# A change to a kernel

A Trainium2 kernel in Tile. Each change is traced through the code before it is run; then its result is given, and at the end why.

## The inputs

From the reference program:

~~~python
D_MODEL = 2048
BATCH = 1
SEQ = 256
DEPTH = 2
N_EVEN = (DEPTH + 1) // 2
N_ODD = DEPTH // 2
DN_ALPHA = (2.0 * DEPTH) ** 0.25
DN_BETA = (8.0 * DEPTH) ** -0.25
LN_EPS = 1e-5
CS_BLOCK = 128
POOL_WIDTH = D_MODEL // 2
POOL_WINDOWS = (2, 4, 8, 16)
POOL_GROUPS = len(POOL_WINDOWS)
POOL_GROUP_DIM = POOL_WIDTH // POOL_GROUPS
SB_HEADS = 8
SB_HEAD_DIM = (D_MODEL - POOL_WIDTH) // SB_HEADS
SB_WIDTH = SB_HEADS * SB_HEAD_DIM
SB_BLOCK = 128
EVEN_IN = POOL_WIDTH + 3 * SB_WIDTH
EVEN_MIX = POOL_WIDTH + SB_WIDTH
SGU_WIDTH = D_MODEL
SGU_GROUPS = 8
SGU_GROUP_DIM = SGU_WIDTH // SGU_GROUPS
SGU_CHUNK = 128
ODD_IN = 2 * SGU_WIDTH
FFN_DIM = 5632
N_EXPERTS = 8
TOP_K = 2
EXPERT_DIM = 1408
kernel_name = 'hybrid_pool_stickbreak_sgu_moe_deepnorm'
_first_inputs = setup_inputs
_narrow_inputs = setup_inputs
~~~

The reference program's inputs, by name, type and shape:

~~~text
x: float32 [1, 256, 2048]
even_w_in: float32 [1, 2048, 4096]
even_pool_w: float32 [1, 4, 256, 256]
even_pool_scale: float32 [1, 1024]
even_w_out: float32 [1, 2048, 2048]
even_ln1_g: float32 [1, 2048]
even_ln1_b: float32 [1, 2048]
even_ffn_w_gu: float32 [1, 2048, 11264]
even_ffn_w_down: float32 [1, 5632, 2048]
even_ln2_g: float32 [1, 2048]
even_ln2_b: float32 [1, 2048]
odd_w_in: float32 [1, 2048, 4096]
odd_sgu_ln_g: float32 [1, 2048]
odd_sgu_ln_b: float32 [1, 2048]
odd_sgu_w: float32 [1, 8, 128, 128]
odd_sgu_b: float32 [1, 8, 128]
odd_w_out: float32 [1, 2048, 2048]
odd_ln1_g: float32 [1, 2048]
odd_ln1_b: float32 [1, 2048]
odd_router: float32 [1, 2048, 8]
odd_moe_w_gu: float32 [1, 8, 2048, 2816]
odd_moe_w_down: float32 [1, 8, 1408, 2048]
odd_ln2_g: float32 [1, 2048]
odd_ln2_b: float32 [1, 2048]
~~~

## The kernel

This version passes the check below. Parts that the changes do not touch are left out, as marked.

~~~python
import math
from contextlib import ExitStack
import numpy as np
import concourse.bass as bass
import concourse.tile as tile
from concourse import mybir
F32 = mybir.dt.float32
F32R = mybir.dt.float32r
BF16 = mybir.dt.bfloat16
I32 = mybir.dt.int32
AF = mybir.ActivationFunctionType
ALU = mybir.AluOpType
AX = mybir.AxisListType
P = 128
D = 2048
KC = D // P
NT = 2
CB = 512
NCB = D // CB
WINDOWS = (2, 4, 8, 16)
NEXP = 8
FF_BLOCKS = 5632 // CB
EXP_W = (512, 512, 384)
EXP_KC = 1408 // P
ALPHA = 4.0 ** 0.25
# ... lines 26 to 40 stand in the diff
    i = np.arange(P)
    c[:, C_IDENT:C_IDENT + P] = np.eye(P)
    c[:, C_NSUF:C_NSUF + P] = np.where(i[:, None] >= i[None, :], -1.0, 0.0)
    c[:, C_NONE:C_NONE + P] = -1.0
    c[:, C_NEG:C_NEG + P] = np.where(i[:, None] >= i[None, :], -1e30, 0.0)
    c[:, C_LT:C_LT + P] = i[:, None] < i[None, :]
    c[:, C_ONE:C_ONE + P] = 1.0
    c[:, C_IOTA1:C_IOTA1 + P] = i[None, :] + 1
    c[:, C_IOTA8:C_IOTA8 + NEXP] = np.arange(NEXP)[None, :] - NEXP
    pos = np.arange(2 * P)
    for g, w in enumerate(WINDOWS):
        cnt = np.minimum(pos + 1, w).astype(np.float32)
        s, t = pos[:, None], pos[None, :]
        m = np.where((s <= t) & (s > t - w), np.float32(1.0) / cnt[None, :], np.float32(0.0))
        m = (m - np.eye(2 * P, dtype=np.float32)).astype(np.float32)
        o = C_BAND + g * 384
# ... lines 57 to 59 left out
class Trunk:
    def __init__(self, ctx, tc, i, out):
        self.ctx, self.tc, self.nc, self.i, self.out = ctx, tc, tc.nc, i, out
    def pool(self, name, bufs=1, side=None, space=None):
        kw = {} if space is None else {"space": space}
        return self.tc.tile_pool(name=name, bufs=bufs, side=side, **kw)
    def acc(self):
        return self.pacc.tile([P, CB], F32, tag="acc", name="acc")
    def ps(self):
# ... lines 69 to 98 stand in the diff
    def transpose4(self, src, n=4):
        ps = self.ps()
        for j in range(n):
            self.nc.tensor.transpose(ps[:, j * P:(j + 1) * P], src[:, j * P:(j + 1) * P], self.ident)
        return ps
    def load_gb(self, g, b, units=False):
        res = []
        for v in (g, b):
            if units:
                ts = [self.unit("gb", F32, [P, D // 2]) for _ in range(2)]
                for k, u in enumerate(ts):
                    self.nc.sync.dma_start(u, v[k * (D // 2):(k + 1) * (D // 2)].partition_broadcast(P))
                res.append([ts[n // 2][:, (n % 2) * CB:(n % 2 + 1) * CB] for n in range(NCB)])
            else:
                r = self.praw.tile([P, D], F32, tag="raw", name="gb")
                self.nc.sync.dma_start(r, v.partition_broadcast(P))
                res.append([r[:, n * CB:(n + 1) * CB] for n in range(NCB)])
        return res
    def stats_tile(self):
        return self.psm.tile([P, NCB, 6], F32, tag="stats", name="stats", bufs=4)
    def rstd(self, stats):
        nc, s = self.nc, self.psm
        mv = s.tile([P, 2], F32, tag="mv", name="mv", bufs=4)
        nc.vector.bn_aggr(mv, stats)
        v = s.tile([P, 1], F32, tag="lnv", name="lnv", bufs=4)
        y = s.tile([P, 1], F32, tag="lny", name="lny", bufs=4)
        q = s.tile([P, 1], F32, tag="lnq", name="lnq", bufs=4)
        nc.vector.tensor_scalar(v, mv[:, 1:2], EPS, None, ALU.add)
        nc.vector.tensor_scalar(y.bitcast(I32), v.bitcast(I32), -0.5, RSQRT_MAGIC, ALU.mult, ALU.add)
        for _ in range(3):
            nc.vector.scalar_tensor_tensor(q, y, v, y, ALU.mult, ALU.mult)
# ... lines 130 to 135 stand in the diff
        v.scalar_tensor_tensor(x if out is None else out, x, rstd, B, ALU.mult, ALU.add)
    def add_stats(self, t, n, acc, stats, first):
        nc = self.nc
        hs = self.h[t][:, n * CB:(n + 1) * CB]
        if first:
            nc.vector.scalar_tensor_tensor(hs, hs, ALPHA, acc, ALU.mult, ALU.add)
        else:
# ... lines 143 to 160 stand in the diff
            xh, xl = xT[t, k // 8]
            return xh[:, k % 8, :], xl[:, k % 8, :]
        return lhs
# ... lines 164 to 196 stand in the diff
                    for t in range(NT):
                        v[t] = self.unit("v", F32, [P, 1024])
                if 2 <= n < 6:
# ... lines 200 to 207 stand in the diff
                        tok = pa.tile([P, CB], F32, tag="tok", name="tok", bufs=2)
                        nc.scalar.mul(tok, acc, 1.0 / math.sqrt(P) if n % 2 == 0 else 1.0)
                        ps = self.transpose4(tok).rearrange("p (c t) -> p c t", c=4)
                        nc.vector.tensor_copy(qk[n][:, :, t * P:(t + 1) * P], ps)
                    else:
                        p = pa.tile([P, CB], F32, tag="p", name="p", bufs=3)
                        nc.scalar.copy(p, acc)
# ... lines 215 to 219 left out
        def mlhs(k, t):
# ... lines 221 to 223 left out
    def attention(self, half, qT, kT, v):
        nc, pa = self.nc, self.pa
        if self.mixA is None:
            self.mixA = {t: (self.unit("mAh"), self.unit("mAl")) for t in range(NT)}
        W = 3 * P
        for hl in range(4):
            head = half * 4 + hl
            Z = self.ps()
            mm = nc.tensor.matmul
            mm(Z[:, 0:256], kT[:, hl, 0:P], qT[:, hl, :], start=True, stop=False, skip_group_check=True)
            mm(Z[:, 256:W], kT[:, hl, P:], qT[:, hl, P:], start=False, stop=False, skip_group_check=True)
            mm(Z[:, 0:P], self.identb, self.negm, start=False, stop=False, skip_group_check=True)
            mm(Z[:, 256:W], self.identb, self.negm, start=False, stop=False, skip_group_check=True)
            L = pa.tile([P, W], F32, tag="attL", name="attL", bufs=2)
            nc.scalar.activation(L, Z[:, :W], AF.Abs)
# ... lines 239 to 246 stand in the diff
            hs = slice(head * P, (head + 1) * P)
            mm(O[:, 0:256], v[0][:, hs], a[:, 0:256], start=True, stop=False, skip_group_check=True)
            mm(O[:, P:256], v[1][:, hs], a[:, 256:W], start=False, stop=True, skip_group_check=True)
            for t in range(NT):
                hi, lo = self.mixA[t]
                self.split_evac(O[:, t * P:(t + 1) * P], hi[:, head, :], lo[:, head, :])
    def pool_mixer(self, n, t):
        nc, pa = self.nc, self.pa
        mm = nc.tensor.matmul
        if self.mixP is None:
            self.mixP = {}
        if t not in self.mixP:
            self.mixP[t] = (self.unit("mPh"), self.unit("mPl"))
        hi, lo = self.mixP[t]
        for gl in range(2):
            g = n * 2 + gl
            bo = g * 384
            ps = self.ps()
            for c in range(2):
                cs = slice(gl * 256 + c * P, gl * 256 + (c + 1) * P)
# ... lines 267 to 269 left out
                else:
                    mm(o, self.p[0][:, cs], self.band[:, bo + P:bo + 256], start=c == 0, stop=False,
                       skip_group_check=True)
                    mm(o, self.p[1][:, cs], self.band[:, bo + 256:bo + 384], start=False, stop=True,
                       skip_group_check=True)
# ... lines 275 to 277 left out
            for d in range(2):
                for c in range(2):
                    mm(y[:, d * P:(d + 1) * P], self.poolw[:, g, c, d * P:(d + 1) * P], dT[:, c, :],
                       start=d == 0 and c == 0, stop=c == 1, skip_group_check=True)
            for d in range(2):
# ... lines 283 to 286 left out
                nc.vector.scalar_tensor_tensor(lo[:, ch, :], ys, sc, hi[:, ch, :].bitcast(F32),
                                               ALU.mult, ALU.subtract)
    def out_proj(self, w, lhs, g, b):
        stats = [self.stats_tile() for _ in range(NT)]
        for n in range(NCB):
            groups = [(*self.load_split(w[n, kg], 4, CB), 4) for kg in range(4)]
            if n == NCB - 1:
                G, B = self.load_gb(g, b)
            for t in range(NT):
# ... lines 296 to 302 stand in the diff
        with self.pool("ffn", side="right") as pf:
            def gate_up(j):
                accs = {}
                hT = {}
                for u in range(2):
                    groups = [(*self.load_split(i["even_ffn_gu"][j, u, kg], 4, CB), 4) for kg in range(4)]
                    for t in range(NT):
                        accs[u, t] = self.block(groups, lhs, t)
                        if u == 1:
                            hT[t] = self.swiglu(pf, accs[0, t], accs[1, t], CB, 4, "f")
                return hT
            def down(j, hT, last):
                groups = [(*self.load_split(i["even_ffn_down"][j, n], 4, CB), 4) for n in range(NCB)]
                order = [(t, n) for t in range(NT) for n in range(NCB)] if last else \
                        [(t, n) for n in range(NCB) for t in range(NT)]
                G = B = None
                if last:
                    G, B = self.load_gb(i["even_ln2_g"], i["even_ln2_b"])
                for t, n in order:
                    acc = self.block([groups[n]], lambda k, t: (hT[t][0][:, k, :], hT[t][1][:, k, :]), t)
                    self.add_stats(t, n, acc, stats[t] if last else None, j == 0)
                return G, B
# ... lines 325 to 330 stand in the diff
            G, B = down(FF_BLOCKS - 1, prev, True)
# ... lines 332 to 338 stand in the diff
        hi = pf.tile([P, 4, P], F32R, tag="hTh", name="hTh", bufs=4)
        lo = pf.tile([P, 4, P], F32R, tag="hTl", name="hTl", bufs=4)
# ... lines 341 to 347 stand in the diff
        with self.pool("sgu", side="right") as pg:
            wT = pg.tile([P, 8, P], F32, tag="sguw", name="sguw", bufs=1)
            bB = pg.tile([P, 8, P], F32, tag="sgub", name="sgub", bufs=1)
            v = {(t, hf): pg.tile([P, 1024], F32, tag="sguv", name="sguv", bufs=4)
                 for t in range(NT) for hf in range(2)}
            mT = {}
            stats = [self.stats_tile() for _ in range(NT)]
            G = B = None
            for n in range(8):
                groups = [(*self.load_split(i["odd_w_in"][n, kg], 4, CB), 4) for kg in range(4)]
                if n == 1:
                    nc.sync.dma_start(wT, i["odd_sgu_w"].rearrange("p (g t) -> p g t", g=8))
# ... lines 360 to 365 stand in the diff
                    acc = self.block(groups, lhs, t)
                    if n < 4:
                        vs = v[t, n // 2][:, (n % 2) * CB:(n % 2 + 1) * CB]
                        nc.scalar.activation(vs, acc, AF.Gelu_apprx_tanh)
                        nc.vector.bn_stats(stats[t][:, n, :], vs)
                        if n == 3:
                            mean, rstd = self.rstd(stats[t])
                            for q in range(4):
                                vs = v[t, q // 2][:, (q % 2) * CB:(q % 2 + 1) * CB]
                                self.ln_apply(vs, mean, rstd, G[q], B[q])
                                ps = self.ps()
                                for j in range(4):
                                    c = q * 4 + j
                                    nc.tensor.matmul(ps[:, j * P:(j + 1) * P],
                                                     v[t, q // 2][:, (c % 8) * P:(c % 8 + 1) * P],
                                                     wT[:, c // 2, :], start=True, stop=True)
                                if q % 2 == 0:
                                    mT[t, q // 2] = self.unit("mT", F32)
                                nc.vector.tensor_tensor(
                                    mT[t, q // 2][:, (q % 2) * 4:(q % 2) * 4 + 4, :].rearrange(
                                        "p (g c) t -> p g c t", c=2),
                                    ps.rearrange("p (g c t) -> p g c t", g=2, c=2),
                                    bB[:, q * 2:q * 2 + 2, :].unsqueeze(2).to_broadcast([P, 2, 2, P]),
                                    ALU.add)
                    else:
                        q = n - 4
# ... lines 392 to 398 stand in the diff
                            mix[t, q // 2] = (self.unit("mxh"), self.unit("mxl"))
                        hi, lo = mix[t, q // 2]
                        self.split_evac(m, hi[:, cs, :], lo[:, cs, :])
        return self.lhs_of(mix)
    def moe(self, stats, G, B):
        nc, tc, i = self.nc, self.tc, self.i
        with self.pool("moe", side="right") as pm:
            self.pm = pm
            router = pm.tile([P, KC, NEXP], F32, tag="router", name="router", bufs=1)
            nc.sync.dma_start(router, i["odd_router"].rearrange("p (k e) -> p k e", k=KC))
# ... lines 409 to 438 stand in the diff
                if t == 1:
                    mm(pp[:, :NEXP], self.c[:, C_ONE:C_ONE + P], sel[0], start=False, stop=True)
                pos1[t] = pm.tile([P, NEXP], F32, tag="pos1", name="pos1", bufs=2)
                nc.vector.scalar_tensor_tensor(pos1[t], pp[:, :NEXP], 1.0, sel[t], ALU.add, ALU.mult)
            cnt = self.ps()
            mm(cnt[:, :NEXP], self.c[:, C_ONE:C_ONE + P], sel[0], start=True, stop=False)
            mm(cnt[:, :NEXP], self.c[:, C_ONE:C_ONE + P], sel[1], start=False, stop=True)
# ... lines 446 to 492 stand in the diff
        def small(tag, w=NEXP):
            return s.tile([P, w], F32, tag=tag, name=tag, bufs=2)
        logits = small("logits")
        vec.tensor_copy(logits, lg[:, :NEXP])
        m8 = small("m8")
        vec.max(m8, logits)
        eq = small("eq")
        i8 = self.c[:, C_IOTA8:C_IOTA8 + NEXP]
        idx = small("idx", 1)
        ohs = []
        for r in range(2):
            if r == 0:
                vec.tensor_scalar(eq, logits, m8[:, 0:1], None, ALU.is_equal)
# ... lines 506 to 510 left out
            vec.tensor_scalar(oh, i8, idx, None, ALU.is_equal)
            ohs.append(oh)
# ... lines 513 to 515 left out
        vec.tensor_tensor(ex, m8[:, 1:2], m8[:, 0:1], ALU.subtract)
        nc.scalar.activation(ex, ex, AF.Exp)
        vec.tensor_scalar(w1, ex, 1.0, None, ALU.add)
        vec.reciprocal(w1, w1)
        vec.tensor_tensor(w2, ex, w1, ALU.mult)
        sel = small("sel")
        gates = small("gates")
        vec.tensor_tensor(sel, ohs[0], ohs[1], ALU.add)
# ... lines 524 to 570 stand in the diff
            for u in range(2):
                groups = []
                for kg in range(4):
                    if b < 2:
                        src = i["odd_moe_gu"][e, b * 2 + u, kg]
                    else:
                        src = i["odd_moe_gu2"][e, u, kg]
                    groups.append((*self.load_split(src, 4, w), 4))
# ... lines 579 to 587 stand in the diff
            groups = []
            for kg, kc in enumerate((4, 4, 3)):
                src = i["odd_moe_down"][e, n][:, kg * 4 * CB:kg * 4 * CB + kc * CB]
# ... lines 591 to 597 stand in the diff
                ps = self.ps()
# ... lines 599 to 620 stand in the diff
        for t in range(NT):
            nc.sync.dma_start(self.h[t], i["x"][t * P:(t + 1) * P, :])
# ... lines 623 to 634 stand in the diff
    with ExitStack() as ctx:
        Trunk(ctx, tc, i, out).build()
def pack_cols(w, cols, kgroups, width):
    kc = w.shape[0] // (P * kgroups)
    v = np.stack([w[:, c:c + width] for c in cols])
    v = v.reshape(len(cols), kgroups, kc, P, width)
    return np.ascontiguousarray(v.transpose(0, 1, 3, 2, 4)).reshape(len(cols), kgroups, P, kc * width)
def layouts(x, even_w_in, even_pool_w, even_pool_scale, even_w_out, even_ln1_g, even_ln1_b,
            even_ffn_w_gu, even_ffn_w_down, even_ln2_g, even_ln2_b,
            odd_w_in, odd_sgu_ln_g, odd_sgu_ln_b, odd_sgu_w, odd_sgu_b, odd_w_out,
            odd_ln1_g, odd_ln1_b, odd_router, odd_moe_w_gu, odd_moe_w_down,
            odd_ln2_g, odd_ln2_b):
    a = {}
    x2 = np.ascontiguousarray(x[0])
# ... lines 649 to 653 left out
    a["even_w_in"] = pack_cols(even_w_in[0], cols, 4, CB)
    a["even_pool_w"] = np.ascontiguousarray(
        even_pool_w[0].reshape(4, 2, P, 256).transpose(2, 0, 1, 3)).reshape(P, 4 * 2 * 256)
    a["even_pool_scale"] = np.ascontiguousarray(even_pool_scale[0].reshape(8, P).T)
    wo = pack_cols(even_w_out[0], range(0, D, CB), 4, CB)
    a["even_w_out"] = np.ascontiguousarray(wo[:, [2, 3, 0, 1]])
    for n, v in (("even_ln1_g", even_ln1_g), ("even_ln1_b", even_ln1_b), ("even_ln2_g", even_ln2_g),
                 ("even_ln2_b", even_ln2_b), ("odd_ln1_g", odd_ln1_g), ("odd_ln1_b", odd_ln1_b),
                 ("odd_ln2_g", odd_ln2_g), ("odd_ln2_b", odd_ln2_b),
                 ("odd_sgu_ln_g", odd_sgu_ln_g), ("odd_sgu_ln_b", odd_sgu_ln_b)):
        a[n] = np.ascontiguousarray(v[0])
    ff = FF_BLOCKS * CB
    cols = [c for j in range(FF_BLOCKS) for c in (j * CB, ff + j * CB)]
    a["even_ffn_gu"] = pack_cols(even_ffn_w_gu[0], cols, 4, CB).reshape(FF_BLOCKS, 2, 4, P, 4 * CB)
# ... lines 668 to 673 stand in the diff
    a["odd_router"] = np.ascontiguousarray(
        odd_router[0].reshape(KC, P, NEXP).transpose(1, 0, 2)).reshape(P, KC * NEXP)
    ed = EXP_KC * P
    gu = odd_moe_w_gu[0]
    a["odd_moe_gu"] = np.stack([pack_cols(gu[x], [0, ed, CB, ed + CB], 4, CB) for x in range(NEXP)])
    a["odd_moe_gu2"] = np.stack([pack_cols(gu[x], [2 * CB, ed + 2 * CB], 4, EXP_W[2]) for x in range(NEXP)])
    wd = odd_moe_w_down[0].reshape(NEXP, EXP_KC, P, NCB, CB)
    a["odd_moe_down"] = np.ascontiguousarray(wd.transpose(0, 3, 2, 1, 4)).reshape(NEXP, NCB, P, EXP_KC * CB)
    return a
def build_nc(shapes):
# ... lines 684 to 686 left out
    out = nc.dram_tensor("out_0_dram", (NT * P, D), F32, kind="ExternalOutput").ap()
# ... lines 688 to 696 left out
~~~

## The check

Each version is built for the chip and then run in the instruction-level simulator with its race detector on. The run must end, and the outputs must be finite and agree with the reference within bounds. A version can fail by a data race, a semaphore race, a deadlock, NaN or inf, wrong values, a read of memory that it has not written, or a refusal by the build. The simulator fills memory that was never written with NaN and refuses most reads of bytes that still belong to an earlier tile. Tile gives a tile its slot at its first write; tiles of one tag take their slots in the order in which the code first writes them, while other ready work may be reordered; a deadlock over slots is found when the kernel is built. The race detector takes semaphore waits and drains, with what follows from them, as order. Queue order serves between TensorE's matmuls and transposes, except in the row-tile case below; on another engine it does not order a compute instruction's write after an earlier compute instruction's read, whatever the distance. It also counts as data races, when nothing orders them, two engines on one PSUM bank and 32-partition quadrant, reads included; two matmuls from different row tiles of one tiling mode into one bank and quadrant; and two Pool instructions in which different Q7 cores both read or both write the same 16 partitions, the cores being counted from each operand's start partition. A wait on an engine's compute instruction covers its earlier compute instructions. Most reads of SBUF or PSUM bytes last written under another tensor's name are refused, padding included.

## Change 1, to the kernel above

~~~diff
--- before.py
+++ after.py
@@ -26,15 +26,15 @@
 EPS = 1e-5
 RSQRT_MAGIC = float(0x5F3759DF)
 C_IDENT = 0
-C_NSUF = 128
-C_NONE = 256
-C_NEG = 384
-C_LT = 512
-C_ONE = 640
-C_IOTA1 = 768
-C_IOTA8 = 896
-C_MAIN = 904
-C_BAND = C_MAIN
+C_LT = 128
+C_ONE = 256
+C_IOTA1 = 384
+C_IOTA8 = 512
+C_MAIN = 520
+C_NSUF = C_MAIN
+C_NONE = C_NSUF + 128
+C_NEG = C_NONE + 128
+C_BAND = C_NEG + 128
 C_ALL = C_BAND + 4 * 384
 def make_consts():
     c = np.zeros((P, C_ALL), np.float32)
@@ -69,30 +69,38 @@
         return self.pps.tile([P, CB], F32, tag="ps", name="ps")
     def unit(self, name, dt=F32R, shape=None):
         return self.punit.tile(shape or [P, 8, P], dt, tag="unit", name=name)
-    def load_split(self, src, kc, w):
+    def load_split(self, src, kc, w, parts=1):
         nc = self.nc
         raw = self.praw.tile([P, kc, w], F32, tag="raw", name="raw")
-        nc.sync.dma_start(raw, src.rearrange("p (k n) -> p k n", k=kc))
         wh = self.pw.tile([P, kc, w], F32R, tag="wh", name="wh")
         wl = self.pw.tile([P, kc, w], F32R, tag="wl", name="wl")
-        nc.scalar.copy(wh, raw)
-        nc.vector.tensor_tensor(wl, raw, wh.bitcast(F32), ALU.subtract)
+        src = src.rearrange("p (k n) -> p k n", k=kc)
+        step = kc // parts
+        for q in range(0, kc, step):
+            qs = slice(q, q + step)
+            nc.sync.dma_start(raw[:, qs, :], src[:, qs, :])
+            nc.scalar.copy(wh[:, qs, :], raw[:, qs, :])
+            nc.vector.tensor_tensor(wl[:, qs, :], raw[:, qs, :], wh[:, qs, :].bitcast(F32), ALU.subtract)
         return wh, wl
     def mm3(self, acc, xh, xl, wh, wl, first, last):
         mm = self.nc.tensor.matmul
         mm(acc, xh, wh, start=first, stop=False)
         mm(acc, xh, wl, start=False, stop=False)
         mm(acc, xl, wh, start=False, stop=last)
+    def blocks(self, groups, lhs, tiles, w=CB):
+        accs = {t: self.acc() for t in tiles}
+        n = sum(g[2] for g in groups)
+        k0 = 0
+        for wh, wl, kc in groups:
+            for t in tiles:
+                for j in range(kc):
+                    k = k0 + j
+                    xh, xl = lhs(k, t)
+                    self.mm3(accs[t][:, :w], xh, xl, wh[:, j, :], wl[:, j, :], k == 0, k == n - 1)
+            k0 += kc
+        return accs
     def block(self, groups, lhs, t, w=CB):
-        acc = self.acc()
-        n = sum(g[2] for g in groups)
-        k = 0
-        for wh, wl, kc in groups:
-            for j in range(kc):
-                xh, xl = lhs(k, t)
-                self.mm3(acc[:, :w], xh, xl, wh[:, j, :], wl[:, j, :], k == 0, k == n - 1)
-                k += 1
-        return acc
+        return self.blocks(groups, lhs, [t], w)[t]
     def split_evac(self, src, hi, lo):
         self.nc.scalar.copy(hi, src)
         self.nc.vector.tensor_tensor(lo, src, hi.bitcast(F32), ALU.subtract)
@@ -130,6 +138,10 @@
             nc.vector.tensor_scalar(q, q, -0.5, 1.5, ALU.mult, ALU.add)
             nc.vector.tensor_tensor(y, y, q, ALU.mult)
         return mv[:, 0:1], y
+    def nmr(self, mean, rstd):
+        r = self.psm.tile([P, 1], F32, tag="nmr", name="nmr", bufs=4)
+        self.nc.vector.scalar_tensor_tensor(r, mean, -1.0, rstd, ALU.mult, ALU.mult)
+        return r
     def ln_apply(self, x, mean, rstd, G, B, out=None):
         v = self.nc.vector
         v.scalar_tensor_tensor(x, x, mean, G, ALU.subtract, ALU.mult)
@@ -143,18 +155,32 @@
             nc.vector.tensor_tensor(hs, hs, acc, ALU.add)
         if stats is not None:
             nc.vector.bn_stats(stats[:, n, :], hs)
-    def ln_to_lhs(self, t, stats, G, B, xT):
+    def ln_to_lhs(self, t, stats, which, xT):
+        nc = self.nc
         mean, rstd = self.rstd(stats)
+        gc, bc = self.lncols[:, 2 * which, :], self.lncols[:, 2 * which + 1, :]
         for half in range(2):
             xh = self.unit("xh")
             xl = self.unit("xl")
             for q in range(2):
                 n = half * 2 + q
                 hs = self.h[t][:, n * CB:(n + 1) * CB]
-                self.ln_apply(hs, mean, rstd, G[n], B[n])
+                nc.vector.tensor_scalar(hs, hs, mean, rstd, ALU.subtract, ALU.mult)
                 ps = self.transpose4(hs).rearrange("p (c t) -> p c t", c=4)
-                self.split_evac(ps, xh[:, q * 4:q * 4 + 4, :], xl[:, q * 4:q * 4 + 4, :])
+                f = self.pln.tile([P, 4, P], F32, tag="lnT", name="lnT")
+                for j in range(4):
+                    c = n * 4 + j
+                    nc.scalar.activation(f[:, j, :], ps[:, j, :], AF.Identity, bias=bc[:, c:c + 1],
+                                         scale=gc[:, c:c + 1])
+                self.split_evac(f, xh[:, q * 4:q * 4 + 4, :], xl[:, q * 4:q * 4 + 4, :])
             xT[t, half] = (xh, xl)
+    def finish_h(self, G, B):
+        v = self.nc.vector
+        for t in range(NT):
+            for n in range(NCB):
+                hs = self.h[t][:, n * CB:(n + 1) * CB]
+                v.tensor_tensor(hs, hs, G[n], ALU.mult)
+                v.tensor_tensor(hs, hs, B[n], ALU.add)
     @staticmethod
     def lhs_of(xT):
         def lhs(k, t):
@@ -164,33 +190,44 @@
     def even_mixer(self):
         nc, i = self.nc, self.i
         xT = {}
-        for t in range(NT):
-            for half in range(2):
-                xh, xl = self.unit("x0h"), self.unit("x0l")
-                raw = self.praw.tile([P, 8, P], F32, tag="raw", name="xraw")
-                nc.sync.dma_start(raw, i["xT"][t, half].rearrange("p (k n) -> p k n", k=8))
-                self.split_evac(raw, xh, xl)
-                xT[t, half] = (xh, xl)
+        first = []
+        def load_x(t, half):
+            xh, xl = self.unit("x0h"), self.unit("x0l")
+            raw = self.praw.tile([P, 8, P], F32, tag="raw", name="xraw")
+            nc.sync.dma_start(raw, i["xT"][t, half].rearrange("p (k n) -> p k n", k=8))
+            for q in range(2):
+                qs = slice(q * 4, q * 4 + 4)
+                self.split_evac(raw[:, qs, :], xh[:, qs, :], xl[:, qs, :])
+            xT[t, half] = (xh, xl)
+        for kg in range(4):
+            if kg % 2 == 0:
+                load_x(0, kg // 2)
+            first.append((*self.load_split(i["even_w_in"][0, kg], 4, CB, parts=2 if kg == 0 else 1), 4))
+            if kg % 2 == 0:
+                load_x(1, kg // 2)
+        self.load_consts()
         lhs = self.lhs_of(xT)
         with self.pool("att", side="right") as pa:
             self.pa = pa
-            self.band = pa.tile([P, 4 * 384], F32, tag="band", name="band", bufs=1)
+            self.ca = pa.tile([P, C_ALL - C_MAIN], F32, tag="ca", name="ca", bufs=1)
+            self.band = self.ca[:, C_BAND - C_MAIN:]
+            self.nsuf = self.ca[:, 0:P]
+            self.none = self.ca[:, P:2 * P]
             self.poolw = pa.tile([P, 4, 2, 256], F32, tag="poolw", name="poolw", bufs=1)
             self.pscale = pa.tile([P, 8], F32, tag="pscale", name="pscale", bufs=1)
             self.negm = pa.tile([P, P], BF16, tag="negm", name="negm", bufs=1)
             self.identb = pa.tile([P, P], BF16, tag="identb", name="identb", bufs=1)
-            nc.vector.tensor_copy(self.negm, self.c[:, C_NEG:C_NEG + P])
-            nc.vector.tensor_copy(self.identb, self.ident)
             self.mixA = None
             self.mixP = None
             v = {}
             qk = {}
             for n in range(8):
-                groups = []
-                for kg in range(4):
-                    groups.append((*self.load_split(i["even_w_in"][n, kg], 4, CB), 4))
+                groups = first if n == 0 else [
+                    (*self.load_split(i["even_w_in"][n, kg], 4, CB), 4) for kg in range(4)]
                 if n == 2:
-                    nc.sync.dma_start(self.band, i["consts"][:, C_BAND:C_ALL])
+                    nc.sync.dma_start(self.ca, i["consts"][:, C_MAIN:C_ALL])
+                    nc.vector.tensor_copy(self.negm, self.ca[:, 2 * P:3 * P])
+                    nc.vector.tensor_copy(self.identb, self.ident)
                     nc.sync.dma_start(self.poolw, i["even_pool_w"].rearrange("p (g c d) -> p g c d", g=4, c=2))
                     nc.sync.dma_start(self.pscale, i["even_pool_scale"])
                 if n == 0:
@@ -200,8 +237,9 @@
                     qk[n] = self.unit("qkT", F32, [P, 4, 2 * P])
                 if n == 6:
                     self.p = {}
+                both = self.blocks(groups, lhs, range(NT)) if n == 0 else None
                 for t in range(NT):
-                    acc = self.block(groups, lhs, t)
+                    acc = both[t] if n == 0 else self.block(groups, lhs, t)
                     if n < 2:
                         nc.scalar.copy(v[t][:, n * CB:(n + 1) * CB], acc)
                     elif n < 6:
@@ -239,8 +277,8 @@
             nc.scalar.activation(L, L, AF.Exp, scale=-1.0)
             nc.scalar.activation(L, L, AF.Ln, bias=1.0)
             nc.vector.scalar_tensor_tensor(L, Z[:, :W], 0.0, L, ALU.max, ALU.add)
-            mm(Z[:, :W], self.c[:, C_NSUF:C_NSUF + P], L, start=False, stop=False, skip_group_check=True)
-            mm(Z[:, P:256], self.c[:, C_NONE:C_NONE + P], L[:, 256:W], start=False, stop=True, skip_group_check=True)
+            mm(Z[:, :W], self.nsuf, L, start=False, stop=False, skip_group_check=True)
+            mm(Z[:, P:256], self.none, L[:, 256:W], start=False, stop=True, skip_group_check=True)
             a = pa.tile([P, W], F32, tag="atta", name="atta", bufs=2)
             nc.scalar.activation(a, Z[:, :W], AF.Exp)
             O = self.ps()
@@ -296,7 +334,7 @@
                 acc = self.block(groups, lhs, t)
                 self.add_stats(t, n, acc, stats[t], True)
         return stats, G, B
-    def ffn(self, xT):
+    def ffn(self, xT, G, B):
         nc, i = self.nc, self.i
         lhs = self.lhs_of(xT)
         stats = [self.stats_tile() for _ in range(NT)]
@@ -325,6 +363,8 @@
             prev = None
             for j in range(FF_BLOCKS):
                 hT = gate_up(j)
+                if j == 0:
+                    self.finish_h(G, B)
                 if prev is not None:
                     down(j - 1, prev, False)
                 prev = hT
@@ -332,7 +372,7 @@
         return stats, G, B
     def swiglu(self, pf, gate, up, w, nch, tag):
         nc = self.nc
-        s = pf.tile([P, CB], F32, tag="silu", name="silu", bufs=2)
+        s = self.pln.tile([P, CB], F32, tag="lnT", name="silu")
         nc.scalar.activation(s[:, :w], gate[:, :w], AF.Silu)
         nc.vector.tensor_tensor(s[:, :w], s[:, :w], up[:, :w], ALU.mult)
         ps = self.transpose4(s, nch)
@@ -341,7 +381,7 @@
         pv = ps[:, :w].rearrange("p (c t) -> p c t", c=nch)
         self.split_evac(pv, hi[:, :nch, :], lo[:, :nch, :])
         return hi, lo
-    def sgu(self, xT):
+    def sgu(self, xT, G0, B0):
         nc, i = self.nc, self.i
         lhs = self.lhs_of(xT)
         mix = {}
@@ -360,6 +400,8 @@
                     nc.sync.dma_start(bB.rearrange("p g t -> p (g t)"), i["odd_sgu_b"].partition_broadcast(P))
                     nc.gpsimd.affine_select(wT, wT, pattern=[[0, 8], [1, P]], compare_op=ALU.is_ge, fill=0.0,
                                             base=0, channel_multiplier=-1)
+                if n == 1:
+                    self.finish_h(G0, B0)
                 if n == 3:
                     G, B = self.load_gb(i["odd_sgu_ln_g"], i["odd_sgu_ln_b"])
                 for t in range(NT):
@@ -392,7 +434,7 @@
                         u = pg.tile([P, CB], F32, tag="sguu", name="sguu", bufs=2)
                         nc.scalar.activation(u, acc, AF.Gelu_apprx_tanh)
                         ps = self.transpose4(u).rearrange("p (c t) -> p c t", c=4)
-                        m = pg.tile([P, 4, P], F32, tag="sgum", name="sgum", bufs=2)
+                        m = self.pln.tile([P, 4, P], F32, tag="lnT", name="sgum")
                         cs = slice((q % 2) * 4, (q % 2) * 4 + 4)
                         nc.vector.tensor_tensor(m, ps, mT[t, q // 2][:, cs, :], ALU.mult)
                         if q % 2 == 0:
@@ -409,30 +451,39 @@
             xtok = {}
             sel, pos1, gg = {}, {}, {}
             for t in range(NT):
+                gg[t] = pm.tile([P, 2 * P], F32R, tag="gg", name="gg", bufs=2)
+                nc.vector.tensor_copy(gg[t][:, :P], self.ident)
+                nc.gpsimd.memset(gg[t][:, P:].bitcast(F32), 0.0)
+            for t in range(NT):
                 mean, rstd = self.rstd(stats[t])
+                nmr = self.nmr(mean, rstd) if t else None
                 lg = self.acc()
                 for half in range(2):
                     xtok[t, half] = (self.unit("xth", shape=[P, 1024]), self.unit("xtl", shape=[P, 1024]))
                 for n in range(NCB):
                     hs = self.h[t][:, n * CB:(n + 1) * CB]
-                    self.ln_apply(hs, mean, rstd, G[n], B[n])
+                    if t:
+                        nc.scalar.activation(hs, hs, AF.Identity, bias=nmr, scale=rstd)
+                        nc.vector.tensor_tensor(hs, hs, G[n], ALU.mult)
+                        nc.vector.tensor_tensor(hs, hs, B[n], ALU.add)
+                    else:
+                        self.ln_apply(hs, mean, rstd, G[n], B[n])
                     ps = self.transpose4(hs)
-                    rT = pm.tile([P, CB], F32, tag="silu", name="rT", bufs=2)
+                    rT = self.pln.tile([P, CB], F32, tag="lnT", name="rT")
                     nc.scalar.copy(rT, ps)
                     for j in range(4):
                         k = n * 4 + j
                         nc.tensor.matmul(lg[:, :NEXP], rT[:, j * P:(j + 1) * P], router[:, k, :],
                                          start=k == 0, stop=k == KC - 1)
-                for n in range(NCB):
-                    hs = self.h[t][:, n * CB:(n + 1) * CB]
                     xh, xl = xtok[t, n // 2]
                     cs = slice((n % 2) * CB, (n % 2 + 1) * CB)
-                    self.split_evac(hs, xh[:, cs], xl[:, cs])
+                    nc.scalar.copy(xh[:, cs], hs)
+                    eng = nc.gpsimd if t and n < 3 else nc.vector
+                    eng.tensor_tensor(xl[:, cs], hs, xh[:, cs].bitcast(F32), ALU.subtract)
                 sel[t], gates = self.top2(lg)
-                gt = pm.tile([P, NEXP, 2], F32R, tag="gg", name="gg", bufs=2)
-                nc.scalar.copy(gt[:, :, 0], gates)
-                nc.vector.tensor_tensor(gt[:, :, 1], gates, gt[:, :, 0].bitcast(F32), ALU.subtract)
-                gg[t] = gt
+                gv = gg[t][:, P:P + 2 * NEXP].rearrange("p (e s) -> p e s", s=2)
+                nc.scalar.copy(gv[:, :, 0], gates)
+                nc.vector.tensor_tensor(gv[:, :, 1], gates, gv[:, :, 0].bitcast(F32), ALU.subtract)
                 pp = self.ps()
                 mm = nc.tensor.matmul
                 mm(pp[:, :NEXP], self.c[:, C_LT:C_LT + P], sel[t], start=True, stop=t == 0)
@@ -446,47 +497,49 @@
             most = pm.tile([P, 1], I32, tag="most", name="most", bufs=1)
             nc.vector.tensor_reduce(most, cnt[:, :NEXP], AX.X, ALU.max)
             fstats = [self.stats_tile() for _ in range(NT)]
-            gat = None
+            gat = self.gather(xtok, [pos1[t][:, 0:2] for t in range(NT)], gg, 0, 0)
             for e in range(NEXP):
-                if gat is None:
-                    gat = self.gather(xtok, [pos1[t][:, e:e + 1] for t in range(NT)],
-                                      [gg[t][:, e, :] for t in range(NT)], 0)
-                hT = self.expert_up(e, gat)
-                nxt = None
-                if e + 1 < NEXP:
-                    nxt = self.gather(xtok, [pos1[t][:, e + 1:e + 2] for t in range(NT)],
-                                      [gg[t][:, e + 1, :] for t in range(NT)], 0)
+                cur = gat
+                hT = self.expert_up(e, cur, e % 2)
+                if e % 2 and e + 1 < NEXP:
+                    gat = self.gather(xtok, [pos1[t][:, e + 1:e + 3] for t in range(NT)], gg, e + 1, 0)
                 if e == NEXP - 1:
-                    G, B = self.load_gb(i["odd_ln2_g"], i["odd_ln2_b"], units=True)
-                self.expert_down(e, gat, hT, e == 0, fstats if e == NEXP - 1 else None)
-                gat = nxt
+                    G, B = self.load_gb(i["odd_ln2_g"], i["odd_ln2_b"])
+                self.expert_down(e, cur, e % 2, hT, e == 0, fstats if e == NEXP - 1 else None)
             most_v = nc.values_load(most[0:1, 0:1], min_val=0, max_val=2 * P)
             with tc.If(most_v > P):
                 pr = pm.tile([P, NT, NEXP], F32, tag="pr", name="pr", bufs=1)
-                gr = pm.tile([P, NT, NEXP, 2], F32R, tag="gr", name="gr", bufs=1)
                 for t in range(NT):
                     nc.vector.tensor_copy(pr[:, t, :], pos1[t])
-                    nc.vector.tensor_copy(gr[:, t, :, :], gg[t].bitcast(F32))
-                with tc.For_i(0, NEXP, 1) as e:
-                    gat = self.gather(xtok, [pr[:, t, 0:1] for t in range(NT)],
-                                      [gr[:, t, 0, :] for t in range(NT)], P)
-                    hT = self.expert_up(e, gat)
-                    self.expert_down(e, gat, hT, False, None)
-                    pr2 = pm.tile([P, NT, NEXP], F32, tag="pr2", name="pr2", bufs=1)
-                    gr2 = pm.tile([P, NT, NEXP, 2], F32, tag="gr2", name="gr2", bufs=1)
-                    nc.vector.tensor_copy(pr2, pr)
-                    nc.vector.tensor_copy(gr2, gr.bitcast(F32))
-                    nc.vector.tensor_copy(pr[:, :, 0:NEXP - 1], pr2[:, :, 1:NEXP])
-                    nc.vector.tensor_copy(gr[:, :, 0:NEXP - 1, :], gr2[:, :, 1:NEXP, :])
+                with tc.For_i(0, NEXP, 2) as e:
+                    gat = self.gather(xtok, [pr[:, t, 0:2] for t in range(NT)], gg, 0, P)
+                    for p in range(2):
+                        hT = self.expert_up(e + p, gat, p)
+                        self.expert_down(e + p, gat, p, hT, False, None)
+                    sh = pm.tile([P, NT, 3 * NEXP], F32, tag="sh", name="sh", bufs=1)
+                    for t in range(NT):
+                        gv = gg[t][:, P:P + 2 * NEXP]
+                        nc.vector.tensor_copy(sh[:, t, :NEXP], pr[:, t, :])
+                        nc.vector.tensor_copy(sh[:, t, NEXP:], gv.bitcast(F32))
+                        nc.vector.tensor_copy(pr[:, t, 0:NEXP - 2], sh[:, t, 2:NEXP])
+                        nc.vector.tensor_copy(gv[:, 0:2 * NEXP - 4], sh[:, t, NEXP + 4:3 * NEXP])
                 for t in range(NT):
                     for n in range(NCB):
                         nc.vector.bn_stats(fstats[t][:, n, :], self.h[t][:, n * CB:(n + 1) * CB])
+            k = 0
             for t in range(NT):
                 mean, rstd = self.rstd(fstats[t])
+                nmr = self.nmr(mean, rstd)
                 for n in range(NCB):
                     hs = self.h[t][:, n * CB:(n + 1) * CB]
-                    self.ln_apply(hs, mean, rstd, G[n], B[n])
+                    if k % 3 == 2:
+                        self.ln_apply(hs, mean, rstd, G[n], B[n])
+                    else:
+                        nc.scalar.activation(hs, hs, AF.Identity, bias=nmr, scale=rstd)
+                        nc.vector.tensor_tensor(hs, hs, G[n], ALU.mult)
+                        nc.gpsimd.tensor_tensor(hs, hs, B[n], ALU.add)
                     nc.sync.dma_start(self.out[t * P:(t + 1) * P, n * CB:(n + 1) * CB], hs)
+                    k += 1
     def top2(self, lg):
         nc, s = self.nc, self.pm
         vec = nc.vector
@@ -524,47 +577,54 @@
         vec.tensor_scalar(gates, ohs[0], w1, None, ALU.mult)
         vec.scalar_tensor_tensor(gates, ohs[1], w2, gates, ALU.mult, ALU.add)
         return sel, gates
-    def gather(self, xtok, pos, gates, offset):
+    def gather(self, xtok, pos, gg, e, offset):
         nc, pm = self.nc, self.pm
         mm = nc.tensor.matmul
         Dt = []
         for t in range(NT):
-            d = pm.tile([P, P], F32R, tag="Dt", name="Dt", bufs=4)
-            if offset:
-                nc.vector.tensor_scalar(d, self.iota1, float(offset), pos[t], ALU.add, ALU.is_equal)
-            else:
-                nc.vector.tensor_scalar(d, self.iota1, pos[t], None, ALU.is_equal)
+            d = pm.tile([P, 2, P], F32R, tag="Dt", name="Dt", bufs=2)
+            for p in range(2):
+                if offset:
+                    nc.vector.tensor_scalar(d[:, p, :], self.iota1, float(offset), pos[t][:, p:p + 1],
+                                            ALU.add, ALU.is_equal)
+                else:
+                    nc.vector.tensor_scalar(d[:, p, :], self.iota1, pos[t][:, p:p + 1], None, ALU.is_equal)
             Dt.append(d)
-        ps = self.ps()
-        mm(ps[:, 0:P], Dt[0], self.identr, start=True, stop=True, skip_group_check=True)
-        mm(ps[:, P:256], Dt[1], self.identr, start=False, stop=True, skip_group_check=True)
-        for t in range(NT):
-            mm(ps[:, 256:258], Dt[t], gates[t], start=False, stop=t == 1, skip_group_check=True)
-        DT = pm.tile([P, NT, P], F32R, tag="DT", name="DT", bufs=2)
-        nc.scalar.copy(DT, ps[:, 0:256].rearrange("p (a b) -> p a b", a=2))
-        gs2 = pm.tile([P, 2], F32, tag="gs2", name="gs2", bufs=2)
-        gs = pm.tile([P, 1], F32, tag="gs", name="gs", bufs=2)
-        nc.vector.tensor_copy(gs2, ps[:, 256:258])
-        nc.vector.tensor_tensor(gs, gs2[:, 0:1], gs2[:, 1:2], ALU.add)
         xe = {}
-        for half in range(2):
+        for q in range(4):
             for part in range(2):
-                u = self.unit("xe")
-                for q in range(2):
+                u = self.unit("xe", shape=[P, 4, 2 * P])
+                for r in range(2):
                     ps = self.ps()
-                    for j in range(4):
-                        o = ps[:, j * P:(j + 1) * P]
-                        cs = slice((q * 4 + j) * P, (q * 4 + j + 1) * P)
+                    for j in range(2):
+                        o = ps[:, j * 256:(j + 1) * 256]
+                        c = q * 4 + r * 2 + j
+                        cs = slice((c % 8) * P, (c % 8 + 1) * P)
                         for t in range(NT):
-                            mm(o, xtok[t, half][part][:, cs], Dt[t], start=t == 0, stop=t == 1)
-                    nc.scalar.copy(u[:, q * 4:q * 4 + 4, :], ps.rearrange("p (c t) -> p c t", c=4))
-                xe[half, part] = u
-        return xe, DT, gs
-    def expert_up(self, e, gat):
+                            mm(o, xtok[t, c // 8][part][:, cs], Dt[t].rearrange("p a b -> p (a b)"),
+                               start=j == 0 and t == 0, stop=t == 1, skip_group_check=True)
+                    nc.scalar.copy(u[:, r * 2:r * 2 + 2, :], ps.rearrange("p (c t) -> p c t", c=2))
+                xe[q, part] = u
+        DTs, gss = [], []
+        for p in range(2):
+            ps = self.ps()
+            for t in range(NT):
+                mm(ps[:, t * 256:(t + 1) * 256], Dt[t][:, p, :], gg[t], start=t == 0, stop=True,
+                   skip_group_check=True)
+            DT = pm.tile([P, NT, P], F32R, tag="DT", name="DT", bufs=3)
+            pv = ps.rearrange("p (a b) -> p a b", a=2)
+            nc.scalar.copy(DT, pv[:, :, 0:P])
+            gs = pm.tile([P, 1], F32, tag="gs", name="gs", bufs=4)
+            nc.vector.tensor_reduce(gs, pv[:, :, P + 2 * (e + p):P + 2 * (e + p) + 2], AX.XY, ALU.add)
+            DTs.append(DT)
+            gss.append(gs)
+        return xe, DTs, gss
+    def expert_up(self, e, gat, p):
         i, pm = self.i, self.pm
         xe = gat[0]
         def lhs(k, t):
-            return xe[k // 8, 0][:, k % 8, :], xe[k // 8, 1][:, k % 8, :]
+            ts = slice(p * P, (p + 1) * P)
+            return xe[k // 4, 0][:, k % 4, ts], xe[k // 4, 1][:, k % 4, ts]
         hT = []
         for b, w in enumerate(EXP_W):
             accs = []
@@ -579,9 +639,9 @@
                 accs.append(self.block(groups, lhs, 0, w))
             hT.append(self.swiglu(pm, accs[0], accs[1], w, w // P, "m"))
         return hT
-    def expert_down(self, e, gat, hT, first, stats):
+    def expert_down(self, e, gat, p, hT, first, stats):
         nc, i, pm = self.nc, self.i, self.pm
-        _, DT, gs = gat
+        DT, gs = gat[1][p], gat[2][p]
         def lhs(k, t):
             return hT[k // 4][0][:, k % 4, :], hT[k // 4][1][:, k % 4, :]
         for n in range(NCB):
@@ -591,7 +651,7 @@
                 groups.append((*self.load_split(src, kc, CB), kc))
             acc = self.block(groups, lhs, 0)
             yh = pm.tile([P, CB], F32R, tag="yh", name="yh", bufs=2)
-            yl = pm.tile([P, CB], F32R, tag="yl", name="yl", bufs=2)
+            yl = pm.tile([P, CB], F32R, tag="yl", name="yl", bufs=1)
             nc.scalar.mul(yh, acc, gs)
             nc.vector.scalar_tensor_tensor(yl, acc, gs, yh.bitcast(F32), ALU.mult, ALU.subtract)
             for t in range(NT):
@@ -599,22 +659,26 @@
                 nc.tensor.matmul(ps, DT[:, t, :], yh, start=True, stop=False)
                 nc.tensor.matmul(ps, DT[:, t, :], yl, start=False, stop=True)
                 self.add_stats(t, n, ps, None if stats is None else stats[t], first)
+    def load_consts(self):
+        nc, i = self.nc, self.i
+        nc.sync.dma_start(self.c, i["consts"][:, 0:C_MAIN])
+        nc.sync.dma_start(self.lncols, i["ln_cols"].rearrange("p (a c) -> p a c", a=4))
     def build(self):
         nc, ctx, i = self.nc, self.ctx, self.i
         e = ctx.enter_context
         pc = e(self.pool("const"))
         self.psm = e(self.pool("small"))
+        self.pln = e(self.pool("ln", 2))
         self.praw = e(self.pool("raw", 4))
         self.pw = e(self.pool("w", 4))
         self.punit = e(self.pool("units", 18))
         self.pacc = e(self.pool("acc", 4, space=bass.MemoryType.PSUM))
         self.pps = e(self.pool("ps", 4, space=bass.MemoryType.PSUM))
         self.c = pc.tile([P, C_MAIN], F32, tag="c", name="c")
-        self.identr = pc.tile([P, P], F32R, tag="identr", name="identr")
-        nc.sync.dma_start(self.c, i["consts"][:, 0:C_MAIN])
+        self.lncols = pc.tile([P, 4, KC], F32, tag="lncols", name="lncols")
         self.ident = self.c[:, C_IDENT:C_IDENT + P]
         self.iota1 = self.c[:, C_IOTA1:C_IOTA1 + P]
-        nc.vector.tensor_copy(self.identr, self.ident)
+        nc.scalar.preload_act_table_set("natural_log_exp_and_others")
         mlhs = self.even_mixer()
         ph = e(self.pool("h", side="right"))
         self.h = [ph.tile([P, D], F32, tag=f"h{t}", name=f"h{t}") for t in range(NT)]
@@ -623,12 +687,12 @@
         stats, G, B = self.out_proj(i["even_w_out"], mlhs, i["even_ln1_g"], i["even_ln1_b"])
         xT = {}
         for t in range(NT):
-            self.ln_to_lhs(t, stats[t], G, B, xT)
-        stats, G, B = self.ffn(xT)
+            self.ln_to_lhs(t, stats[t], 0, xT)
+        stats, G, B = self.ffn(xT, G, B)
         xT = {}
         for t in range(NT):
-            self.ln_to_lhs(t, stats[t], G, B, xT)
-        mlhs = self.sgu(xT)
+            self.ln_to_lhs(t, stats[t], 1, xT)
+        mlhs = self.sgu(xT, G, B)
         stats, G, B = self.out_proj(i["odd_w_out"], mlhs, i["odd_ln1_g"], i["odd_ln1_b"])
         self.moe(stats, G, B)
 def trunk_kernel(tc, i, out):
@@ -668,6 +732,8 @@
     wd = even_ffn_w_down[0].reshape(FF_BLOCKS, 4, P, NCB, CB)
     a["even_ffn_down"] = np.ascontiguousarray(wd.transpose(0, 3, 2, 1, 4)).reshape(FF_BLOCKS, NCB, P, 4 * CB)
     a["odd_w_in"] = pack_cols(odd_w_in[0], [2048, 2560, 3072, 3584, 0, 512, 1024, 1536], 4, CB)
+    a["ln_cols"] = np.ascontiguousarray(np.stack(
+        [v[0].reshape(KC, P).T for v in (even_ln1_g, even_ln1_b, even_ln2_g, even_ln2_b)], axis=1)).reshape(P, 4 * KC)
     a["odd_sgu_w"] = np.ascontiguousarray(odd_sgu_w[0].transpose(2, 0, 1)).reshape(P, 8 * P)
     a["odd_sgu_b"] = np.ascontiguousarray(odd_sgu_b[0].reshape(8 * P))
     a["odd_w_out"] = pack_cols(odd_w_out[0], range(0, D, CB), 4, CB)
~~~

### Trace

1. Hunks in order.
- Constants: `C_NSUF`, `C_NONE`, `C_NEG` move behind `C_MAIN` (904 to 520).
- `load_split` can run in parts. `blocks` takes several tiles. `nmr` is new.
- `ln_to_lhs` normalizes h and applies g and b after the transpose, through tag `lnT`. `finish_h` completes h later.
- `even_mixer` interleaves x and weight loads, and `ca` replaces `band`.
- `ffn` and `sgu` take G and B. `silu`, `sgum` and `rT` use `lnT`.
- `moe` widens `gg`, splits work over engines and gathers expert pairs; the overflow loop steps by 2.
- `yl` falls to one buffer. `identr` goes, `lncols` comes. A table preload and the `ln_cols` layout are added.

2. Constants. The main part is 0..519, with iota8 at 512..519. `C_NSUF`=520, `C_NONE`=648, `C_NEG`=776, `C_BAND`=904, `C_ALL`=2440. `ca` holds 1920 columns: nsuf 0..127, none 128..255, neg 256..383, band from 384. `self.ca[:, 2 * P:3 * P]` is neg, and `make_consts` writes by name. The DMA into `ca` at n=2 precedes `negm` in the code, and attention needs qT, which is made only at n of 2 and above. `load_consts()` precedes the first read of `self.ident`. Offsets and writers agree.

3. `load_split`: kc=4, parts=2 gives q=0,2, so both halves of raw, wh and wl are written. kc=3, parts=1 gives one trip of 3. In `load_x`, q=0,1 covers all 8 chunks. Before n=0 four wh, four wl and eight units are held, within 4, 4 and 18. The raw tiles are released by their own splits, so n=0 does not starve.

4. `blocks`: two accumulators in separate banks. The first group gives k=0..3 for t=0, then k=0..3 for t=1; the last gives 12..15 with stop at 15. Start falls once per bank, at k=0. `block` with one tile gives the former order.

5. Is the late affine right? `tensor_scalar(hs, hs, mean, rstd, subtract, mult)` gives the normalized h. After the transpose, partition p of chunk c is feature 128c+p. `v[0].reshape(KC, P).T` stacked on axis 1 gives `[P, 4, KC]`, with rows g1, b1, g2, b2. `which`=0 takes 0 and 1; `which`=1 takes 2 and 3. Column c is the matching [P,1] scale and bias.
For h itself, `finish_h` follows gate_up(0), and the first `add_stats` is in `down(0)` at j=1. In `sgu` it comes at n=1, before `out_proj` reads h. Each is applied once.

6. Could holding G and B block raw? They hold 2 of 4 slots. gate_up(0) loads through the other two, and its splits do not wait for `finish_h`. In `sgu` the first pair ends at n=1 and the second is loaded at n=3. In `moe` the first pair ends in the normalization of t=1; at e=7 the new pair holds two across the If, and the inner loads use two. No cycle arises.

7. `lnT` has two slots of 2048 bytes. Each tile is consumed by the split, transpose or router matmuls following it, and none survives an iteration. For w=384, `transpose4(s, 3)` reads only the 384 written columns.

8. Space. Common pools: raw 32768, w 65536, units 73728, h 16384, sum 188416 bytes.
Before: const 4128, small 896, giving 193440. The moe pool adds about 34016 plus top2 tiles of some 800: about 228256. That exceeds 208 KiB and yet passes, so the builder evidently allows close to 224 KiB = 229376 here.
After: const 2336, small 1024, ln 4096, giving 195872. Moe: router 512, gg 2048, pos1 64, most 32, hT 16384, Dt 2048, DT 3072, gs 128, yh 4096, yl 2048, pr and sh 256, top2 about 800: 31488. The total of 227360 is below the old one. Sgu: 195872+28672=224544, against 226208 before. Attention has no h: 179488 plus printed tiles of about 32800 is about 212300, leaving some 17000 for the omitted mixer tiles.

9. Units in `moe`: xtok 8, xe 8, so 16 of 18. At e=1 the next gather follows `expert_up(1)`, the last reader of the old xe. Its first two units take the free slots; the rest follow those reads. DT: DT[0] was last read by `expert_down(0)`, DT[1] is live, two are new: 3 slots. gs has 4. Dt lives only within one gather, and 2 slots serve.

10. The gather's PSUM groups. For j=0, t=0 start clears the bank; t=1 adds. For j=1, t=0 the bits are clear and it overwrites; t=1 adds. These are the page's rules for `has_written` (the Trainium skill, "PSUM — Partial Sum Buffer"). Each output is 256 columns, 512 in all: one bank. Chunk c=q*4+r*2+j lands in `u[:, r*2+j]`, and the reader uses `xe[k // 4, ...][:, k % 4, ts]`. For k=13: q=3, r=0, j=1, and it matches.

11. DT: `Dt[t][:, p, :]` against `gg[t]` gives 128 columns of one-hot transpose and 128 of gates. t=0 clears, t=1 overwrites its half. `pv[:, :, P + 2 * (e + p):...+2]` is [P,2,2], and `AX.XY` sums hi, lo and both t. Calls use e=0,2,4,6 with pos columns e..e+1; at e=5 the slice is 6:8. VectorE has one PSUM input here, which is legal. ScalarE's copy and the reduce share a bank, and Tile orders them.

12. Are all of `gg`'s columns written? Identity covers 0..127, memset 128..255, gates 128..143, which precede the gather. The memset goes through `.bitcast(F32)`. Whether a build check objects to f32r matmul bytes written as F32, the Trainium skill does not say; the value is zero. This stays a small residue.

13. Engine split: nmr = mean·(-1)·rstd, so Identity gives (x-mean)·rstd, then G and B. In this split Pool touches only SBUF (`hs`, `xh`, `xl`, B), all from partition 0, so each core keeps its partitions. Tile supplies the cross-engine waits, and the output DMA follows the last writer. For t=1, xl for n=0..2 comes from Pool and n=3 from VectorE, at disjoint columns.

14. Overflow loop: e=0,2,4,6, with weights e+p up to 7. `sh` takes pr in 0..7 and gates in 8..23. `pr[0:6]` receives 2..7 and `gv[0:12]` receives 12..23, a shift of two experts. The stale tail is never reached in four trips. At run time e+1 does not exceed 7; how the builder bounds the loop value is not printed.

15. `preload_act_table_set("natural_log_exp_and_others")` names a set in the Trainium skill's "ScalarE: Activation LUTs". Its call form cannot be checked; other functions still get loads before their activations.

16. Weighing: no fault followed from a step. The riskiest new access is the `gg[t]` read over 256 columns in `gather`, closed by `nc.gpsimd.memset(gg[t][:, P:].bitcast(F32), 0.0)`. What remains is builder refusal over that write's dtype, the bound of e+p, or the preload call. The forecast is a pass.

Verdict before the run: it passes the check (chance of passing: 80 in 100).

### Result

The version deadlocked.

~~~text
DeadlockException: Deadlock detected!
Tile raw_15254 (needed by I-15114, BassTileConditionalBlock from kernel.py::510) is waiting for a slot of tag 'raw' (without tag= or offset=, a tile's tag is its name) of pool 'raw' (bufs=4); only 2 of that tag's slots are held (by gb_14832, gb_14834), but this control-flow block can't start until as many are free as its body uses.
If the tiles on a line above must be live at the same time, raise bufs= for their tag or give some of them another tag.
  line 760, in kernel: nc = build_nc({n: v.shape for n, v in a.items()})
  line 754, in build_nc: with tile.TileContext(nc) as tc:
~~~

## Trying a fix

The message names `gb_14832` and `gb_14834` as the two held `raw` slots of four; the conditional block waits for `raw_15254` until as many are free as its body uses. Those tiles come from the changed call `self.load_gb(i["odd_ln2_g"], i["odd_ln2_b"])` at e=7, which dropped `units=True`. They are read only after `tc.If(most_v > P)`, in work on `h`, which its body writes too, so they cannot be released before it, while the body's many `load_split` calls use more than two slots. Each waits for the other. The pair must not hold `raw` at the If. Restoring units would not serve: `xtok` holds 8, the pair would take 4, and the body's `gather` now needs 8, which is 20 against 18. Loading after the If supplies free slots and no space. No other conditional is printed.

~~~diff
--- before.py
+++ after.py
@@ -504,6 +504,4 @@
                 if e % 2 and e + 1 < NEXP:
                     gat = self.gather(xtok, [pos1[t][:, e + 1:e + 3] for t in range(NT)], gg, e + 1, 0)
-                if e == NEXP - 1:
-                    G, B = self.load_gb(i["odd_ln2_g"], i["odd_ln2_b"])
                 self.expert_down(e, cur, e % 2, hT, e == 0, fstats if e == NEXP - 1 else None)
             most_v = nc.values_load(most[0:1, 0:1], min_val=0, max_val=2 * P)
@@ -527,4 +525,5 @@
                     for n in range(NCB):
                         nc.vector.bn_stats(fstats[t][:, n, :], self.h[t][:, n * CB:(n + 1) * CB])
+            G, B = self.load_gb(i["odd_ln2_g"], i["odd_ln2_b"])
             k = 0
             for t in range(NT):
~~~

All four `raw` slots can now be free at the If, and afterwards only two are needed. Units hold 8 for `xtok` and leave 10 for the body's 8. Other tags that the body allocates have no tile that must outlive it. The patch adds no bytes. Tracing reached the scheduler, so the loop bounds and preload call were accepted; a race or wrong value that the deadlock hid remains the risk. A pass is likely. Chance of passing: 85 in 100.

The patched version passed the check.

The run confirms that with the pair loaded after the block the version builds and passes; it was not run on a chip. The patch cures the fault. Its cost is that the G and B loads can no longer be issued before the last `expert_down` or before the conditional block. The `units` branch of `load_gb` stays in the code, with no printed call that asks for it.

## Why change 1 failed

The rule behind the message: a control-flow block starts only when a tag's free slots, with those already held by tiles that its body uses, reach the number of tiles of that tag that the body uses, `bufs` at most. Before the change, `units=True` put this pair in four tiles of tag `unit`. With eight for xtok and four for the body's xe, that made 16 of 18, and no pair spanned the block in `raw`.

On a chip. The build stops while the instructions are being ordered, so no program exists and nothing reaches a chip.

The trace in hindsight. Step 6 went wrong. It saw that "at e=7 the new pair holds two across the If" and then closed with "the inner loads use two. No cycle arises." That treats the body as ordinary code, whose loads could take turns in two slots. What a conditional block needs before it starts was never checked. The printed code showed the risk: a pair read after `tc.If`, a body that calls `load_split` repeatedly on the same tag, and a diff line that dropped `units=True`. An If is scheduled as a discrete unit, so its slots have to be counted as one demand.

Step 9 counted 16 of 18 units in the gather but did not ask why the pair had left that tag. The totals for `moe` in step 8 recount correctly. The residues of steps 12, 14 and 15 (the `memset` through `.bitcast(F32)`, the bound of `e + p`, and the table preload) stand unchanged in the patched version, so none was a fault under this check.

To carry over. **To carry over.** When a tile stays live into or across a control-flow block such as `tc.If`, count its tag's free slots at the block, with those already held by tiles that the body uses, against the tiles of that tag that the body uses, `bufs` at most, because the block starts only when they reach that many. Taking turns in the remaining slots, which can work for straight-line code, does not count.
